# A change to a kernel

A Trainium2 kernel in raw Bass. Each change is traced through the code before it is run; then its result is given, and at the end why.

## The inputs

From the reference program:

~~~python
D_MODEL = 1024
BATCH = 1
SEQ = 256
DEPTH = 2
DEC_BATCH = 8
DEC_SEQ = 16
PAST_LEN = 256
CHUNK = 64
N_HEADS = 16
HEAD_DIM = D_MODEL // N_HEADS
D_FF = 2816
CONV_K = 31
N_A = DEPTH // 2
N_B = DEPTH - N_A
N_SUB = 3
ALPHA = float((2 * DEPTH) ** 0.25)
BETA = float((8 * DEPTH) ** -0.25)
Q_BLOCK = 128
LN_EPS = 1e-5
kernel_name = 'yoco_conformer_fox_stream_step'
_drawn_inputs = setup_inputs
def setup_inputs(seed: int = 0) -> dict:
    key = jax.random.key(seed)
    ks = jax.random.split(key, 40)
    n = lambda i, shape, s: jax.random.normal(ks[i], shape, jnp.float32) * s
    D = D_MODEL
    return {
        'x_prompt': n(0, (BATCH, SEQ, D), 1.0),
        'x_sample': n(1, (DEC_BATCH, DEC_SEQ, D), 1.0),
        'cache_conv': n(2, (N_A, DEC_BATCH, CONV_K - 1, D), 0.5),
        'cache_k': n(3, (DEC_BATCH, PAST_LEN, N_HEADS, HEAD_DIM), 1.0),
        'cache_v': n(4, (DEC_BATCH, PAST_LEN, N_HEADS, HEAD_DIM), BETA),
        'cache_logf': jax.nn.log_sigmoid(3.0 + n(5, (DEC_BATCH, PAST_LEN, N_HEADS), 1.0)),
        'c_prompt': n(6, (BATCH, D), 1.0),
        'c_sample': n(7, (DEC_BATCH, D), 1.0),
        'w_ada': n(8, (DEPTH, D, N_SUB * 3 * D), 0.1 * D ** -0.5),
        'b_ada': n(9, (DEPTH, N_SUB * 3 * D), 0.01),
        'ln_g': 1.0 + n(10, (DEPTH, N_SUB, D), 0.01),
        'ln_b': n(11, (DEPTH, N_SUB, D), 0.01),
        'ffn_w_gate': n(12, (DEPTH, 2, D, D_FF), D ** -0.5),
        'ffn_w_up': n(13, (DEPTH, 2, D, D_FF), D ** -0.5),
        'ffn_w_down': n(14, (DEPTH, 2, D_FF, D), BETA * D_FF ** -0.5),
        'pw1_w': n(15, (N_A, D, 2 * D), D ** -0.5),
        'pw1_b': n(16, (N_A, 2 * D), 0.01),
        'dw_w': n(17, (N_A, CONV_K, D), CONV_K ** -0.5),
        'dw_b': n(18, (N_A, D), 0.01),
        'conv_ln_g': 1.0 + n(19, (N_A, D), 0.01),
        'conv_ln_b': n(20, (N_A, D), 0.01),
        'pw2_w': n(21, (N_A, D, D), BETA * D ** -0.5),
        'pw2_b': n(22, (N_A, D), 0.01),
        'w_ada_kv': n(23, (D, 2 * D), 0.1 * D ** -0.5),
        'b_ada_kv': n(24, (2 * D,), 0.01),
        'w_k': n(25, (D, D), D ** -0.5),
        'w_v': n(26, (D, D), BETA * D ** -0.5),
        'w_f': n(27, (D, N_HEADS), D ** -0.5),
        'b_f': jnp.linspace(1.0, 6.0, N_HEADS, dtype=jnp.float32) + n(28, (N_HEADS,), 0.01),
        'w_q': n(29, (N_B, D, D), D ** -0.5),
        'w_o': n(30, (N_B, D, D), BETA * D ** -0.5),
    }
def setup_inputs(seed=0):
    import zlib
    import numpy as np
    out = dict(_drawn_inputs(seed))
    spreads = {}
    factors = {'cache_logf': 8.0,
     'b_ada': 3.721,
     'pw1_b': 5.351,
     'dw_b': 8.0,
     'conv_ln_g': 8.0,
     'conv_ln_b': 8.0,
     'pw2_b': 7.823,
     'b_ada_kv': 3.964}
    for name, (base, spread) in spreads.items():
        noise = np.random.default_rng([zlib.crc32(name.encode()), seed]).standard_normal(out[name].shape)
        drawn = base * np.exp(spread * noise) if base else spread * noise
        out[name] = __import__('jax').numpy.asarray(drawn.astype(out[name].dtype))
    for name, factor in factors.items():
        out[name] = (out[name] * factor).astype(out[name].dtype)
    return out
~~~

## The kernel

This version passes the check below. Parts that the changes do not touch are left out, as marked.

~~~python
from contextlib import ExitStack
import numpy as np
import concourse.bass as bass
from concourse import mybir
F32 = mybir.dt.float32
F32R = mybir.dt.float32r
ALU = mybir.AluOpType
ACT = mybir.ActivationFunctionType
AX = mybir.AxisListType
P = 128
D = 1024
KT = D // P
SEQ = 256
DB, DS = 8, 16
# ... lines 15 to 24 left out
NG = 1 + DB
# ... lines 26 to 28 left out
RING = 4
# ... lines 30 to 33 left out
U_FFN0 = 0
U_PW1 = U_FFN0 + FFN_UNITS
# ... lines 36 to 38 left out
U_V = U_K + KT
U_FFN2 = U_V + KT
U_Q = U_FFN2 + FFN_UNITS
U_O = U_Q + KT
U_FFN3 = U_O + KT
N_UNITS = U_FFN3 + FFN_UNITS
# ... lines 45 to 50 stand in the diff
    PAR["_end"] = (0, PAR["_end"][1] + n)
PAR["_end"] = (0, 0)
_par("ln_g", 7 * KT)
_par("ln_b", 7 * KT)
_par("cln_g", KT)
_par("cln_b", KT)
# ... lines 57 to 63 left out
PARTS = ((0, 1), (1, 1), (2, 2), (4, 2), (6, 2))
C_ID, C_ONES, C_SEL9, C_SELH, C_MP, C_MS, C_ONE = 0, 128, 256, 265, 521, 649, 665
N_CONST = 793
def build_program(nc, W, ADA, par_d, con_d, x_d, c_d, conv_d, kt_d, v_d, lf_d, wf_d,
                  y_o, kT_o, v_o, lf_o, conv_o, ncp_d, ncs_d):
    with ExitStack() as ctx:
        place = [(nc.sbuf_base + 31) // 32 * 32]
        def at(name, shape, offset, dt=F32):
            return nc.alloc_sbuf_tensor_at(name, shape, dt, offset=offset)
        def sb(name, shape, dt=F32):
            n = int(np.prod(shape[1:])) * 4
            o = place[0]
            place[0] += (n + 31) // 32 * 32
            return at(name, shape, o, dt)
        def sem(name):
            return ctx.enter_context(nc.semaphore(name))
        xa = sb("xa", [P, KT, T])
        z = sb("z", [P, KT, T])
        hH = sb("hH", [P, KT, T], F32R)
        hL = sb("hL", [P, KT, T], F32R)
# ... lines 84 to 87 left out
        hid = place[0]
        hidH = sb("hidH", [P, FT, T], F32R)
        hidL = sb("hidL", [P, FT, T], F32R)
        BLK = KT * T * 4
        land = at("land", [P, FIRST_CHUNKS, 2, 4, 256], hid)
        h32 = at("h32", [P, KT, T], hid + 3 * BLK)
        uP = at("uP", [P, KT, HIST + SEQ], hid)
        uS = at("uS", [P, KT, DB, HIST + DS], hid + KT * (HIST + SEQ) * 4)
        conv_st = at("conv_st", [P, KT, HIST * NG], hid + 2 * BLK)
# ... lines 97 to 106 left out
        hH_off = hH.manual_sbuf_range[0]
        lfS = at("lfS", [H, DB, NK], hH_off)
        lfP = at("lfP", [H, SEQ], hH_off + DB * NK * 4)
        hL_off = hL.manual_sbuf_range[0]
# ... lines 111 to 131 left out
        mods = sb("mods", [P, KT * N_VEC, NG])
# ... lines 133 to 135 left out
        Am = sb("Am", [P, 2, KT, NG])
        Bm = sb("Bm", [P, 2, KT, NG])
        Gm = sb("Gm", [P, 2, KT, NG])
# ... lines 139 to 159 left out
        assert place[0] <= nc.sbuf_usable_end, place[0] - nc.sbuf_usable_end
        ident = con[:, C_ID:C_ID + P]
        ones = con[:, C_ONES:C_ONES + P]
        bank = [ctx.enter_context(nc.psum_tensor(f"bank{i}", [P, 512], F32)) for i in range(8)]
        MEAN, VAR, ADB = bank[6], bank[4], bank[7]
        def pcol(name, c=0, n=1):
            a = PAR[name][0]
            return par[:, bass.ds(a + c, n)]
        par_in, wf_in, con_in, x_in, c_in, convc_in, lf_in, conv_out = (sem(n) for n in (
            "par_in", "wf_in", "con_in", "x_in", "c_in", "convc_in", "lf_in", "conv_out"))
        land_in = [sem(f"land_in{i}") for i in range(FIRST_CHUNKS)]
        w_in = [sem(f"w_in{i}") for i in range(RING)]
        w_hi = sem("w_hi")
        w_lo = sem("w_lo")
        w_used = sem("w_used")
        a_in = [sem(f"a_in{i}") for i in range(2)]
        a_mm, a_ev, a_tr, a_mod = (sem(n) for n in ("a_mm", "a_ev", "a_tr", "a_mod"))
        cact_ok, init_dve, init_pool = sem("cact_ok"), sem("init_dve"), sem("init_pool")
        z_ready = sem("z_ready")
        c_mm, cs_done, xc_done, xcp_done, y0_done = (sem(n) for n in (
            "c_mm", "cs_done", "xc_done", "xcp_done", "y0_done"))
        sq_done, sqs_done, ys_done, mean_ok, var_ok, msq_done = (sem(n) for n in (
            "sq_done", "sqs_done", "ys_done", "mean_ok", "var_ok", "msq_done"))
# ... lines 183 to 190 stand in the diff
        sg_done = [sem(f"sg_done{i}") for i in range(4)]
        prod = [sem(f"prod{i}") for i in range(4)]
        hidh = [sem(f"hidh{i}") for i in range(4)]
        hidl = [sem(f"hidl{i}") for i in range(4)]
        hist_ok, sig_done, u_done, tapP, tapS, convst_ok = (sem(n) for n in (
            "hist_ok", "sig_done", "u_done", "tapP", "tapS", "convst_ok"))
        diag_done, cv_mm, prod_done, pacc_done, fin1_done = (sem(n) for n in (
            "diag_done", "cv_mm", "prod_done", "pacc_done", "fin1_done"))
        silu_done = sem("silu_done")
        kf_done, vs_done, f_mm, lf_chain, lfe_done, lfg_done, ncum_done, lfo_done = (sem(n) for n in (
            "kf_done", "vs_done", "f_mm", "lf_chain", "lfe_done", "lfg_done", "ncum_done", "lfo_done"))
        kv_out, nc_out, fin_out = sem("kv_out"), sem("nc_out"), sem("fin_out")
        q_done, qp_done, qbd_done = sem("q_done"), sem("qp_done"), sem("qbd_done")
        kn_in = sem("kn_in")
        kp_in, vp_in, sk_in, sv_in = ([sem(f"{n}{i}") for i in range(2)] for n in ("kp_in", "vp_in", "sk_in", "sv_in"))
        om_done, o_mm = sem("om_done"), sem("o_mm")
        s_mm, nm_done, p_done, ri_done, pn_done, t_mm, pt_done, pv_mm, o_done = (sem(n) for n in (
            "s_mm", "nm_done", "p_done", "ri_done", "pn_done", "t_mm", "pt_done", "pv_mm", "o_done"))
        y_done = sem("y_done")
# ... lines 210 to 212 left out
        M_S0, M_S1, M_PW2, M_S2, M_KV, M_S3, M_S4, M_O, M_S5 = range(9)
        FFN_M = [M_S0, M_S2, M_S3, M_S5]
        FFN_U = [U_FFN0, U_FFN1, U_FFN2, U_FFN3]
# ... lines 216 to 232 left out
        def over_tokens(ap, k):
            return ap.unsqueeze(3).to_broadcast([P, k, DB, DS])
        block = ctx.enter_context(nc.Block())
        @block.sync
        def _(sp):
            def w_unit(n, slot, wait=True):
                if wait:
                    sp.wait_ge(w_lo, n - (RING - 1))
                sp.dma_start(raw[:, slot, :], W[n]).then_inc(w_in[slot], 16)
            def w_units(n, count, wait=True):
                for j in range(count):
                    w_unit(n + j, j % RING, wait)
            def ada_chunk(c):
                sp.wait_ge(a_mm, c)
                for j in range(2):
# ... lines 248 to 255 stand in the diff
                if na < 11:
                    with sp.Fori(na, 11) as i:
                        w_units(u + RING + RING * i, RING)
                if nd:
                    with sp.Fori(0, 2) as i:
                        for dd in range(4):
                            ada_chunk(c + na + 4 * i + dd)
                            for j in range(3):
                                w_unit(u + 48 + 12 * i + 3 * dd + j, (3 * dd + j) % RING)
                else:
                    with sp.Fori(0, 5) as i:
                        w_units(u + 48 + RING * i, RING)
# ... lines 268 to 277 stand in the diff
            sp.dma_start(conv_in[:], conv_d).then_inc(convc_in, 16)
            with sp.Fori(0, 4) as i:
                ada_chunk(CH_S1 + 2 * i)
                ada_chunk(CH_S1 + 2 * i + 1)
                w_units(U_PW1 + RING + RING * i, RING)
            w_units(U_PW2 + RING, RING)
# ... lines 284 to 287 left out
            w_units(U_K + RING, RING)
            sp.wait_ge(ncum_done, NG)
# ... lines 290 to 292 left out
            w_units(U_V, 3 * RING)
# ... lines 294 to 298 left out
            w_units(U_Q + RING, RING)
            sp.wait_ge(kv_out, 32)
            sp.wait_ge(nc_out, 48)
            sp.wait_ge(hl_done, 8 * M_S4 + 8)
            sp.wait_ge(xa_done, 5 * KT)
# ... lines 304 to 326 left out
            w_units(U_O, RING)
# ... lines 328 to 350 left out
            w_units(U_O + RING, RING)
# ... lines 352 to 358 left out
        def _(pool):
            g = nc.gpsimd
            g.memset(qbd[:], 0.0).then_inc(init_pool, 1)
            def center(n, q):
                pool.wait_ge(cs_done, n + 1)
                if q == 2:
                    pool.wait_ge(xa_done, KT * (n + (n == 0)))
                if q == 0:
                    g.tensor_tensor(z[:, 0, :], z[:, 0, :], cS[:], ALU.subtract).then_inc(y0_done, 1)
                else:
                    ks = slice(2 * q, 2 * q + 2)
                    g.tensor_tensor(xa[:, ks, :], xa[:, ks, :], cS[:].unsqueeze(1).to_broadcast([P, 2, T]),
                                    ALU.subtract).then_inc(xcp_done, 1)
            def add_tile(n, k):
                pool.wait_ge(z_ready, 2 + KT * n + k + 1)
                if k == 2:
                    g.tensor_tensor(zs[:], z[:, 1, :], z[:, 2, :], ALU.add).then_inc(ys_done, 1)
                elif k > 2:
                    pool.wait_ge(ys_done, 5 * n + k - 2)
                    g.tensor_tensor(zs[:], zs[:], z[:, k, :], ALU.add).then_inc(ys_done, 1)
            def add_square(n, k):
                pool.wait_ge(sq_done, KT * n + k + 1)
                if k == 1:
                    g.tensor_tensor(sqs[:], sqb[:, 0], sqb[:, 1], ALU.add).then_inc(sqs_done, 1)
                else:
                    pool.wait_ge(sqs_done, 6 * n + k - 1)
                    g.tensor_tensor(sqs[:], sqs[:], sqb[:, k % 2], ALU.add).then_inc(sqs_done, 1)
            def sums(n):
                for q in (0, 2, 3):
                    center(n, q)
                for k in range(1, KT - 1):
                    add_tile(n, k)
                    add_square(n, k)
# ... lines 392 to 400 stand in the diff
                        pool.wait_ge(x_in, 16)
                    dd = streams(dst[:, ks, SEQ:T])
                    g.tensor_tensor(dd, streams(z[:, ks, SEQ:T]),
                                    over_tokens(Am[:, mi % 2, ks, 1:NG], nk), ALU.mult).then_inc(hs1_done, nk)
                    pool.wait_ge(hs1_done, KT * mi + k0 + nk)
                    g.tensor_tensor(dd, dd, over_tokens(Bm[:, mi % 2, ks, 1:NG], nk), ALU.add)\
                        .then_inc(hs_done, nk)
            def residual(e):
                for k in range(KT):
                    c = e * KT + k
                    g.tensor_scalar(xa[:, k, :], z[:, k, :], gA[:, c:c + 1], bA[:, c:c + 1],
                                    ALU.mult, ALU.add).then_inc(xa_done, 1)
# ... lines 413 to 423 left out
            def add_products(d, j):
# ... lines 425 to 428 left out
                g.tensor_tensor(pacc[:, j], tprod[:, s0 % PRODS], tprod[:, (s0 + 1) % PRODS], ALU.add)\
                    .then_inc(pacc_done, 2)
                for t in range(2, TAPS_POOL):
                    pool.wait_ge(prod_done, g0 + t + 1)
                    pool.wait_ge(pacc_done, PRODS + g0 + t)
                    g.tensor_tensor(pacc[:, j], pacc[:, j], tprod[:, (s0 + t) % PRODS], ALU.add)\
# ... lines 435 to 461 left out
            pool.wait_ge(hl_done, 8 * M_KV + 8)
# ... lines 463 to 467 left out
            def pair_q(pr, s):
                for hh in range(2):
                    rows = slice(HD * hh, HD * hh + HD)
                    g.tensor_copy(qP[rows, s, hh, :], q32[rows, pr, 0:SEQ]).then_inc(qp_done, 1)
                    pool.wait_ge(qp_done, 2 * pr + hh + 1)
            def block_q(b, s):
                g.tensor_copy(knS[:, s], Kn[:, :, bass.ds(DS * b, DS)]).then_inc(qbd_done, 1)
                pool.wait_ge(qbd_done, 3 * b + 1)
                for hh in range(2):
                    rows = slice(HD * hh, HD * hh + HD)
# ... lines 478 to 502 left out
        def _(act):
            a = nc.scalar
            def refill(n, slot, wait_used=True):
                if wait_used:
                    act.wait_ge(w_used, n - (RING - 1))
                act.wait_ge(w_in[slot], landed(n, slot))
                a.activation(wH[:, slot, :], raw[:, slot, :], ACT.Copy).then_inc(w_hi, 1)
            def landed(n, slot):
                return 4 * n - 4 * slot + 16
# ... lines 512 to 519 stand in the diff
                op.then_inc(a_mod, 1)
            def shift(n):
                act.wait_ge(c_mm, n + 1)
                a.activation(cS[:], MEAN[:, 0:T], ACT.Copy, scale=float(KT)).then_inc(cs_done, 1)
            def square(n, k):
                if k == 0:
# ... lines 526 to 531 left out
            def mean_square(n, following=None):
                act.wait_ge(mean_ok, n + 1)
                a.activation(mS[:], MEAN[:, 0:T], ACT.Copy).then_inc(ms_done, 1)
                act.wait_ge(ms_done, n + 1)
                a.activation(msq[:], mS[:], ACT.Square).then_inc(msq_done, 1)
                act.wait_ge(vr_done, n + 1)
                a.activation(rstd[:], rstd[:], ACT.Sqrt, bias=eps[:, 0:1]).then_inc(sd_done, 1)
# ... lines 539 to 550 stand in the diff
                            for k in range(k0, k0 + nk):
                                a.activation(src[:, k, 0:SEQ], z[:, k, 0:SEQ], ACT.Identity,
                                             bias=Bm[:, mi % 2, k, 0:1], scale=Am[:, mi % 2, k, 0:1])\
                                    .then_inc(hp_done, 1)
# ... lines 555 to 560 stand in the diff
                    for j in range(2):
                        f, n = 2 * i + j, u + 4 * i + 2 * j
                        act.wait_ge(w_used, n + 1)
                        act.wait_ge(prod[fi], f + 1)
                        a.activation(sg[:, j, :], bank[2 * j][:, 0:T], ACT.Silu).then_inc(sg_done[fi], 1)
                        refill(n + RING, 2 * j)
                        refill(n + RING + 1, 2 * j + 1)
                        act.wait_ge(prod[fi], f + 3)
                        a.activation(hidH[:, f, :], tmp[:, j, :], ACT.Copy).then_inc(hidh[fi], 1)
                        if j == 0 and mods_of is not None:
                            ada_mods(mods_of)
                        if j == 1 and with_ada:
                            ada_evac(c + i)
                n_ln = FFN_LN[fi]
# ... lines 575 to 581 left out
                else:
                    ada_mods(c + na - 1)
                a.preload_act_table(ACT.Sqrt)
                for dd in range(KT):
                    for j in range(3):
                        m = 3 * dd + j
                        if fi < 3 or m < 20:
                            refill(u + 48 + m, m % RING)
                        if nd and j == 0:
                            ada_evac(c + na + dd)
                        if nd and j == 1:
                            ada_mods(c + na + dd)
                        if j == 1 and dd > 1:
                            square(n_ln, dd - 1)
                    if dd == 0:
                        shift(n_ln)
                    elif dd == 1:
                        square(n_ln, 0)
                square(n_ln, KT - 1)
                mean_square(n_ln, (ACT.Sigmoid, None, None, None)[fi])
            act.wait_ge(c_in, 16)
# ... lines 603 to 616 stand in the diff
            for i in range(4):
                for j in range(2):
                    d, n = 2 * i + j, U_PW1 + 4 * i + 2 * j
                    act.wait_ge(cv_mm, d + 1)
                    for t in range(TAPS_PE):
                        op = a.activation(diag[:, j, t, :], ident, ACT.Identity, scale=pcol("dw_w", CK * d + t))
                    op.then_inc(diag_done, 1)
                    ada_evac(CH_S1 + d)
                    act.wait_ge(w_used, n + 2)
                    act.wait_ge(u_done, d + 1)
                    a.activation(sg[:, j, :], bank[2 * j + 1][:, 0:T], ACT.Sigmoid,
                                 bias=pcol("pw1_b", KT + d)).then_inc(sig_done, 1)
                    refill(n + RING, 2 * j)
                    refill(n + RING + 1, 2 * j + 1)
                    act.wait_ge(u_done, 2 + d + 1)
                    if d == 2:
                        shift(1)
                    for t in range(TAPS_POOL):
                        k, slot = TAPS_PE + t, (TAPS_POOL * j + t) % PRODS
                        act.wait_ge(pacc_done, TAPS_POOL * d + t + 1)
                        w = pcol("dw_w", CK * d + k)
                        a.activation(tprod[:, slot, 0:SEQ], uP[:, d, k:k + SEQ], ACT.Identity, scale=w)
                        a.activation(tprod[:, slot, SEQ:T].rearrange("p (b t) -> p b t", b=DB),
                                     uS[:, d, :, k:k + DS], ACT.Identity, scale=w).then_inc(prod_done, 1)
                        if t == PRODS:
                            ada_mods(CH_S1 + d)
# ... lines 643 to 648 left out
            for k0, nk in PARTS:
                act.wait_ge(zn_done, KT * 1 + k0 + nk)
                for k in range(k0, k0 + nk):
                    a.activation(h32[:, k, :], z[:, k, :], ACT.Silu, bias=pcol("cln_b", k),
                                 scale=pcol("cln_g", k)).then_inc(silu_done, 1)
                act.wait_ge(silu_done, k0 + nk)
                a.activation(hH[:, k0:k0 + nk, :], h32[:, k0:k0 + nk, :], ACT.Copy).then_inc(hh_done, nk)
            def projected(u, n_ln):
                for d in range(KT):
                    refill(u + RING + d, d % RING)
                    if d == 0:
                        shift(n_ln)
# ... lines 661 to 666 left out
            split_h(M_S2, 2, h32, hH)
# ... lines 668 to 671 left out
            a.activation(lf_e[:], lf_e[:], ACT.Exp, scale=-1.0).then_inc(lfe_done, 1)
# ... lines 673 to 692 left out
            act.wait_ge(xa_done, 5 * KT)
# ... lines 694 to 715 left out
            def body(kind, i, with_ada=False, scores=True):
                for j in range(4):
                    if scores:
                        soft(kind, i, j)
                    before = earlier(kind, i, j - 2)
# ... lines 721 to 737 left out
            split_h(M_S5, 6, h32, hH)
            ffn(3)
            for k in range(KT):
                c = 6 * KT + k
                act.wait_ge(zn_done, KT * 6 + max(k + 1, 2 * (k // 2) + 2 if k > 1 else 0))
                op = a.activation(z[:, k, :], z[:, k, :], ACT.Identity, bias=pcol("ln_b", c), scale=pcol("ln_g", c))
# ... lines 744 to 746 left out
        def _(dve):
            v = nc.vector
            small = [0]
            def step(op):
                small[0] += 1
                op.then_inc(sm_done, 1)
                dve.wait_ge(sm_done, small[0])
            def refill(n, slot):
                dve.wait_ge(w_hi, n + 1)
                v.tensor_tensor(wL[:, slot, :], raw[:, slot, :], wH[:, slot, :].bitcast(F32), ALU.subtract)\
                    .then_inc(w_lo, 1)
            def center(n, k0, nk):
                dve.wait_ge(cs_done, n + 1)
                v.tensor_tensor(xa[:, k0:k0 + nk, :], xa[:, k0:k0 + nk, :],
                                cS[:].unsqueeze(1).to_broadcast([P, nk, T]), ALU.subtract).then_inc(xc_done, 1)
            def normalise(n, h=None):
                def mean_out(k0, nk):
                    ks = slice(k0, k0 + nk)
                    v.tensor_tensor(z[:, ks, :], z[:, ks, :],
                                    mS[:].unsqueeze(1).to_broadcast([P, nk, T]), ALU.subtract)\
                        .then_inc(zc_done, nk)
                def scaled(k0, nk):
                    ks = slice(k0, k0 + nk)
                    dve.wait_ge(zc_done, KT * n + k0 + nk)
                    v.tensor_tensor(z[:, ks, :], z[:, ks, :],
                                    rstd[:].unsqueeze(1).to_broadcast([P, nk, T]), ALU.mult).then_inc(zn_done, nk)
# ... lines 773 to 785 left out
                if h:
                    rest(*h, 0, 1)
                    rest(*h, 1, 1)
                mean_out(4, 2)
                scaled(4, 2)
                if h:
                    rest(*h, 2, 2)
                mean_out(6, 2)
                if h:
                    rest(*h, 4, 2)
# ... lines 796 to 801 stand in the diff
                shift, scale = mods[:, KT * vec:KT * vec + KT, :], mods[:, KT * vec + KT:KT * vec + 2 * KT, :]
                gg = pcol("ln_g", e * KT, KT).unsqueeze(2).to_broadcast([P, KT, NG])
                bb = pcol("ln_b", e * KT, KT).unsqueeze(2).to_broadcast([P, KT, NG])
                step(v.scalar_tensor_tensor(Am[:, mi % 2], scale, 1.0, gg, ALU.add, ALU.mult))
# ... lines 806 to 812 stand in the diff
            def rest(m, src, hi, lo, k0, nk):
                ks = slice(k0, k0 + nk)
                dve.wait_ge(hh_done, KT * m + k0 + nk)
                v.tensor_tensor(lo[:, ks, :], src[:, ks, :], hi[:, ks, :].bitcast(F32), ALU.subtract)\
                    .then_inc(hl_done, nk)
            def rest_h(m, src, hi, lo):
                for k0, nk in PARTS:
                    rest(m, src, hi, lo, k0, nk)
            def gate(r):
                vec = GATE_VEC[r]
                dve.wait_ge(a_mod, 4 * (vec + 1))
                v.tensor_scalar(Gm[:, r % 2], mods[:, KT * vec:KT * vec + KT, :], 1.0,
                                1.0 if r in (1, 4) else 0.5, ALU.add, ALU.mult).then_inc(gm_done, 1)
                dve.wait_ge(gm_done, r + 1)
            def add_residual(r, d, src, par2, bias=None):
# ... lines 828 to 832 left out
                if bias is None:
                    v.scalar_tensor_tensor(z[:, d, 0:SEQ], src[:, 0:SEQ], G[:, d, 0:1], xa[:, d, 0:SEQ],
                                           ALU.mult, ALU.add)
                    v.tensor_tensor(epS[:, par2].rearrange("p (b t) -> p b t", b=DB),
                                    src[:, SEQ:T].rearrange("p (b t) -> p b t", b=DB),
                                    G[:, d, 1:NG].unsqueeze(2).to_broadcast([P, DB, DS]), ALU.mult)\
                        .then_inc(ep1_done, 1)
                else:
                    v.tensor_scalar(z[:, d, 0:SEQ], src[:, 0:SEQ], bias, G[:, d, 0:1], ALU.add, ALU.mult)
                    v.scalar_tensor_tensor(epS[:, par2].rearrange("p (b t) -> p b t", b=DB),
                                           src[:, SEQ:T].rearrange("p (b t) -> p b t", b=DB), bias,
                                           G[:, d, 1:NG].unsqueeze(2).to_broadcast([P, DB, DS]),
                                           ALU.add, ALU.mult).then_inc(ep1_done, 1)
                dve.wait_ge(ep1_done, KT * r + d + 1)
                if bias is not None:
                    v.tensor_tensor(z[:, d, 0:SEQ], z[:, d, 0:SEQ], xa[:, d, 0:SEQ], ALU.add)
                v.tensor_tensor(z[:, d, SEQ:T], epS[:, par2], xa[:, d, SEQ:T], ALU.add).then_inc(z_ready, 1)
            def ffn(fi):
                u, (c, na, nd) = FFN_U[fi], FFN_ADA[fi]
                r, n_ln = FFN_SUB[fi], FFN_LN[fi]
                with dve.Fori(0, 11) as i:
                    for j in range(2):
                        f, n = 2 * i + j, u + 4 * i + 2 * j
                        dve.wait_ge(w_used, n + 2)
                        dve.wait_ge(sg_done[fi], f + 1)
                        v.tensor_tensor(tmp[:, j, :], sg[:, j, :], bank[2 * j + 1][:, 0:T], ALU.mult)\
                            .then_inc(prod[fi], 1)
                        refill(n + RING, 2 * j)
                        refill(n + RING + 1, 2 * j + 1)
                        dve.wait_ge(hidh[fi], f + 1)
                        v.tensor_tensor(hidL[:, f, :], tmp[:, j, :], hidH[:, f, :].bitcast(F32), ALU.subtract)\
                            .then_inc(hidl[fi], 1)
                gate(r)
                dve.wait_ge(xa_done, KT * (r + 1))
                for dd in range(KT):
                    for j in range(2):
                        m = 3 * dd + j
                        if fi < 3 or m < 20:
                            refill(u + 48 + m, m % RING)
# ... lines 872 to 874 left out
                    if dd == KT - 1:
                        for mi in PREP[r]:
                            prepare(mi)
# ... lines 878 to 880 left out
                    if fi < 3 or m < 20:
                        refill(u + 48 + m, m % RING)
                normalise(n_ln, NEXT_H[r])
            PREP = {0: [1], 1: [2], 2: [3, 4], 3: [5], 4: [6], 5: []}
            NEXT_H = {0: (M_S1, h32, hH, hL), 1: (M_S2, h32, hH, hL), 2: (M_KV, kv32, kvH, kvL),
                      3: (M_S4, h32, hH, hL), 4: (M_S5, h32, hH, hL), 5: None}
            dve.sem_inc(z_ready, 2)
            dve.sem_inc(u_done, 2)
            for fi in range(4):
                dve.sem_inc(prod[fi], 2)
            dve.wait_ge(par_in, 16)
            v.memset(eps[:], EPS)
# ... lines 893 to 904 stand in the diff
            dve.sem_inc(pacc_done, PRODS)
            def join(d, j):
                dve.wait_ge(cv_mm, 2 + d + 1)
                dve.wait_ge(tapP, TAPS_DVE * (d + 1))
                dve.wait_ge(tapS, TAPS_DVE * (d + 1))
                v.tensor_tensor(z[:, d, :], z[:, d, :], bank[4 + j][:, 0:T], ALU.add).then_inc(fin1_done, 1)
# ... lines 911 to 915 left out
                v.tensor_tensor(z[:, d, :], z[:, d, :], pacc[:, j], ALU.add).then_inc(z_ready, 1)
            def conv_body(i):
                for j in range(2):
# ... lines 919 to 921 left out
                    v.scalar_tensor_tensor(uP[:, d, HIST:], A[:, 0:SEQ], pcol("pw1_b", d), sg[:, j, 0:SEQ],
                                           ALU.add, ALU.mult)
                    v.scalar_tensor_tensor(uS[:, d, :, HIST:], A[:, SEQ:T].rearrange("p (b t) -> p b t", b=DB),
                                           pcol("pw1_b", d), sg[:, j, SEQ:T].rearrange("p (b t) -> p b t", b=DB),
                                           ALU.add, ALU.mult).then_inc(u_done, 1)
                    refill(n + RING, 2 * j)
                    refill(n + RING + 1, 2 * j + 1)
                    dve.wait_ge(u_done, 2 + d + 1)
                    dve.wait_ge(xa_done, KT + d + 1)
                    zP = z[:, d, 0:SEQ]
                    zS = z[:, d, SEQ:T].rearrange("p (b t) -> p b t", b=DB)
                    for t in range(TAPS_DVE):
                        k = TAPS_PE + TAPS_POOL + t
                        w = pcol("dw_w", CK * d + k)
                        sP, sS = uP[:, d, k:k + SEQ], uS[:, d, :, k:k + DS]
                        if t == 0:
                            v.tensor_scalar(zP, sP, w, pcol("dw_b", d), ALU.mult, ALU.add).then_inc(tapP, 1)
                            v.tensor_scalar(zS, sS, w, pcol("dw_b", d), ALU.mult, ALU.add).then_inc(tapS, 1)
                        else:
                            dve.wait_ge(tapP, TAPS_DVE * d + t)
                            v.scalar_tensor_tensor(zP, sP, w, zP, ALU.mult, ALU.add).then_inc(tapP, 1)
                            dve.wait_ge(tapS, TAPS_DVE * d + t)
                            v.scalar_tensor_tensor(zS, sS, w, zS, ALU.mult, ALU.add).then_inc(tapS, 1)
# ... lines 945 to 949 left out
            normalise(1, (M_PW2, h32, hH, hL))
            def projected(u, r, n_ln, with_bias):
                gate(r)
                dve.wait_ge(xa_done, KT * (r + 1))
                for d in range(KT):
                    if d == 1:
                        center(n_ln, 1, 1)
                    if d == KT - 1:
                        for mi in PREP[r]:
                            prepare(mi)
                    dve.wait_ge(w_used, u + d + 1)
                    add_residual(r, d, bank[d % RING], d % 2, bias=pcol("pw2_b", d) if with_bias else None)
                    refill(u + RING + d, d % RING)
# ... lines 963 to 971 left out
            v.scalar_tensor_tensor(lf_e[:], lf_m[:], -2.0, lf_l[:], ALU.mult, ALU.add).then_inc(lf_chain, 1)
# ... lines 973 to 977 left out
            for b in range(DB):
                v.tensor_tensor_scan(lfS[:, b, :], one_row.to_broadcast([H, NK]), lfS[:, b, :], 0.0,
                                     ALU.mult, ALU.subtract).then_inc(ncum_done, 1)
            v.tensor_tensor_scan(lfP[:], one_row.to_broadcast([H, SEQ]), lf_n[:, 0:SEQ], 0.0,
                                 ALU.mult, ALU.subtract).then_inc(ncum_done, 1)
# ... lines 983 to 1000 left out
            def norm(kind, i, j):
# ... lines 1002 to 1006 left out
                if kind == "p":
                    pr = prS[:, slot, 0:2 * w].rearrange("p (h w) -> p h w", h=2)
                    v.tensor_tensor(pr, pr, rin[:, slot, :].unsqueeze(2).to_broadcast([P, 2, w]), ALU.mult)\
                        .then_inc(pn_done, 1)
                else:
                    v.tensor_scalar(prS[:, slot, 0:w], prS[:, slot, 0:w], rin[:, slot, 0:1], None, ALU.mult)\
# ... lines 1013 to 1019 left out
            def out_stream(i, j):
                dve.wait_ge(o_mm, 4 * i + j + 1)
                for hh in range(2):
                    rows = slice(HD * hh, HD * hh + HD)
# ... lines 1024 to 1038 left out
            dve.wait_ge(xa_done, 5 * KT)
# ... lines 1040 to 1046 left out
            rest_h(M_O, z, hH, hL)
# ... lines 1048 to 1050 left out
        def _(pe):
# ... lines 1052 to 1054 left out
            def unit(n, slot, out, movH, movL, k0=0, nk=8, start=True, stop=True, ready=None):
                pe.wait_ge(w_lo, n + 1)
                for k in range(nk):
                    if ready is not None and k % 2 == 0:
                        pe.wait_ge(hl_done, KT * ready + k + 2)
                    for q, (w, m) in enumerate(((wH, movH), (wH, movL), (wL, movH))):
# ... lines 1061 to 1073 stand in the diff
                        pe.wait_ge(hl_done, KT * ready + k + 2)
                    for j in range(RING):
                        if k == 0:
                            pe.wait_ge(w_lo, n0 + j + 1)
                        three(j, k)
                pe.wait_ge(hl_done, KT * ready + KT)
                for j in range(RING):
                    three(j, KT - 2)
                    three(j, KT - 1).then_inc(w_used, 1)
            def ada_mm(c, tile, waits, bank=ADB, read=None):
                read = c if read is None else read
                if not isinstance(read, int) or read > 0:
                    pe.wait_ge(a_mod, read)
                for half in range(2):
                    waits(half)
                    for j in range(4):
                        op = mm(bank[32 * j:32 * j + 32, 0:256], cact[:, 4 * half + j, :], tile[:, half, j, :],
                                start=half == 0, stop=half == 1)
                op.then_inc(a_mm, 1)
            def ada_tr(c, bank=ADB):
                pe.wait_ge(a_ev, c + 1)
                for j in range(2):
                    op = mm(bank[:, 256 + 16 * j:256 + 16 * j + NG], adaS[:, P * j:P * j + P],
                            con[:, C_SEL9:C_SEL9 + NG], start=True, stop=True)
                op.then_inc(a_tr, 1)
            def ring_waits(c):
                return lambda half: pe.wait_ge(a_in[half], 16 * (c - FIRST_CHUNKS) + 16)
            def ada(c):
                ada_mm(c, araw, ring_waits(c))
                ada_tr(c)
            def shift(n):
                pe.wait_ge(z_ready, 2 + KT * n + 1)
                mm(MEAN[:, 0:T], ones, z[:, 0, :], start=True, stop=True).then_inc(c_mm, 1)
            def stats(n):
                pe.wait_ge(ys_done, 5 * (n + 1))
                mm(MEAN[:, 0:T], ones, zs[:], start=True, stop=False)
# ... lines 1110 to 1112 left out
                mm(MEAN[:, 0:T], ones, z[:, KT - 1, :], start=False, stop=True).then_inc(mean_ok, 1)
                pe.wait_ge(sq_done, KT * (n + 1))
                mm(VAR[:, 0:T], ones, sqb[:, 1], start=False, stop=True).then_inc(var_ok, 1)
            def ffn(fi):
                u, (c, na, nd) = FFN_U[fi], FFN_ADA[fi]
                m = FFN_M[fi]
                def gate_up(i, with_ada, turn_of=None):
                    for j in range(2):
                        f, n = 2 * i + j, u + 4 * i + 2 * j
                        pe.wait_ge(prod[fi], f + 1)
                        unit(n, 2 * j, bank[2 * j][:, 0:T], hH, hL)
                        unit(n + 1, 2 * j + 1, bank[2 * j + 1][:, 0:T], hH, hL)
                        if j == 0 and turn_of is not None:
# ... lines 1126 to 1132 stand in the diff
                if na < 11:
                    gate_up(na, False, c + na - 1)
                    with pe.Fori(na + 1, 11) as i:
                        gate_up(i, False)
                else:
                    ada_tr(c + na - 1)
                for dd in range(KT):
                    pe.wait_ge(z_ready, KT * FFN_LN[fi] + dd + 1)
                    for j, (k0, nk) in enumerate(DOWN_K):
                        n = u + 2 * FT + 3 * dd + j
                        pe.wait_ge(hidl[fi], k0 + nk)
                        unit(n, (3 * dd + j) % RING, bank[4 + dd % 2][:, 0:T], hidH, hidL, k0, nk,
                             start=j == 0, stop=j == 2)
                        if nd and j == 0:
                            ada_mm(c + na + dd, araw, ring_waits(c + na + dd))
                        if nd and j == 1:
                            ada_tr(c + na + dd)
                        if j == 0 and dd == 1:
                            shift(FFN_LN[fi])
# ... lines 1152 to 1162 stand in the diff
                pe.wait_ge(diag_done, d + 1)
                pe.wait_ge(z_ready, 2 + KT + d - 1)
                for t in range(TAPS_PE):
                    first, last = t == 0, t == TAPS_PE - 1
                    mm(bank[4 + j][:, 0:SEQ], diag[:, j, t, :], uP[:, d, t:t + SEQ], start=first, stop=last)
                for t in range(TAPS_PE):
# ... lines 1169 to 1172 left out
            def conv_body(i):
                for j in range(2):
                    d, n = 2 * i + j, U_PW1 + 4 * i + 2 * j
                    pe.wait_ge(u_done, d + 1)
                    unit(n, 2 * j, bank[2 * j][:, 0:T], hH, hL, ready=M_S1)
                    ada_mm(CH_S1 + d, araw, ring_waits(CH_S1 + d))
                    unit(n + 1, 2 * j + 1, bank[2 * j + 1][:, 0:T], hH, hL)
                    if d > 0:
                        taps(d - 1, 1 - j)
                    ada_tr(CH_S1 + d)
                    if d == 2:
                        shift(1)
# ... lines 1185 to 1189 left out
            def projected(u, n_ln, m):
                lead(u, hH, hL, m)
                for j in range(RING):
                    pe.wait_ge(z_ready, 2 + KT * n_ln + j + 1)
                    if j == 0:
                        shift(n_ln)
                    unit(u + RING + j, j, bank[j][:, 0:T], hH, hL)
# ... lines 1197 to 1200 left out
            for k in range(KT):
                if k % 2 == 0:
                    pe.wait_ge(hl_done, KT * M_KV + k + 2)
                op = mm(bank[6][0:H, 0:T], wf[:, k, :], kv32[:, k, :], start=k == 0, stop=k == KT - 1)
            op.then_inc(f_mm, 1)
            lead(U_K, kvH, kvL, M_KV)
# ... lines 1207 to 1209 left out
            for half in range(2):
                if half == 0:
                    pe.wait_ge(kf_done, KT)
                for j in range(RING):
                    n = U_V + RING * half + j
                    pe.wait_ge(w_lo, n + 1)
                    for t in range(3):
                        tok = slice(P * t, P * t + P)
                        for kk in range(2):
                            k = 2 * j + kk
                            for q, (h, w) in enumerate(((kvH, wH), (kvH, wL), (kvL, wH))):
                                op = mm(bank[3 * half + t][:, :], h[:, k, tok],
# ... lines 1222 to 1270 left out
            def values(kind, i, j):
# ... lines 1272 to 1289 left out
                else:
# ... lines 1291 to 1293 left out
                    for t in range(3):
                        rr = P if t < 2 else DS
                        for kk in range(4):
                            pair = slice(P * (4 * hf + kk), P * (4 * hf + kk) + P)
# ... lines 1298 to 1305 left out
            def body(kind, i, with_ada=False, new=True):
                for j in range(4):
# ... lines 1308 to 1316 left out
                    if with_ada and j == 2:
                        ada_mm(CH_S4 + i, araw, ring_waits(CH_S4 + i))
# ... lines 1319 to 1341 left out
        for q, (k0, nk) in enumerate(DOWN_K):
# ... lines 1343 to 1422 left out
~~~

## The check

Each version is built for the chip and then run in the instruction-level simulator with its race detector on. The run must end, and the outputs must be finite and agree with the reference within bounds. A version can fail by a data race, a semaphore race, a deadlock, NaN or inf, wrong values, a read of memory that it has not written, or a refusal by the build. The simulator fills memory that was never written with NaN and refuses most reads of bytes that still belong to an earlier tile.

## Change 1, to the kernel above

~~~diff
--- before.py
+++ after.py
@@ -45,6 +45,7 @@
 V_L0, V_KV, V_L1, N_VEC = 0, 9, 11, 20
 CHUNKS = 4 * N_VEC
 FIRST_CHUNKS = 8
+FIRST = (0, 4, 1, 5, 2, 6, 3, 7)
 PAR = {}
 def _par(name, n):
     PAR[name] = (PAR["_end"][1], n)
@@ -183,8 +184,8 @@
         ms_done, sd_done = sem("ms_done"), sem("sd_done")
         vr_done, rs_done, zc_done, zn_done, pc_done = (sem(n) for n in (
             "vr_done", "rs_done", "zc_done", "zn_done", "pc_done"))
-        ab_done, hp_done, hs1_done, hs_done, hh_done, hl_done, xa_done = (sem(n) for n in (
-            "ab_done", "hp_done", "hs1_done", "hs_done", "hh_done", "hl_done", "xa_done"))
+        ab0_done, ab_done, hp_done, hs1_done, hs_done, hh_done, hl_done, xa_done = (sem(n) for n in (
+            "ab0_done", "ab_done", "hp_done", "hs1_done", "hs_done", "hh_done", "hl_done", "xa_done"))
         sm_done = sem("sm_done")
         gm_done = sem("gm_done")
         ep1_done = sem("ep1_done")
@@ -248,8 +249,8 @@
                     sp.dma_start(araw[:, j], ADA[2 * c + j]).then_inc(a_in[j], 16)
             def ffn(fi):
                 u, (c, na, nd) = FFN_U[fi], FFN_ADA[fi]
-                if fi != 2:
-                    w_units(u, RING, wait=fi > 0)
+                if fi not in (0, 2):
+                    w_units(u, RING)
                 with sp.Fori(0, na) as i:
                     ada_chunk(c + i)
                     w_units(u + RING + RING * i, RING)
@@ -268,10 +269,12 @@
             sp.dma_start(craw[:], c_d).then_inc(c_in, 16)
             sp.dma_start(par[:], par_d).then_inc(par_in, 16)
             sp.dma_start(con[:], con_d).then_inc(con_in, 16)
-            for c in range(FIRST_CHUNKS):
-                sp.dma_start(land[:, c, 0], ADA[2 * c]).then_inc(land_in[c], 16)
-                sp.dma_start(land[:, c, 1], ADA[2 * c + 1]).then_inc(land_in[c], 16)
-            sp.dma_start(z[:], x_d).then_inc(x_in, 16)
+            for p, c in enumerate(FIRST):
+                for j in range(2):
+                    sp.dma_start(land[:, c, j], ADA[2 * c + j]).then_inc(land_in[c], 16)
+                if p == 1:
+                    sp.dma_start(z[:], x_d).then_inc(x_in, 16)
+                    w_units(U_FFN0, RING, wait=False)
             ffn(0)
             sp.dma_start(wf[:], wf_d).then_inc(wf_in, 16)
             sp.wait_ge(mean_ok, 1)
@@ -392,9 +395,12 @@
             def modulate(mi):
                 n, _, _, kv = MODS[mi]
                 dst = kv32 if mi in (3, 4) else h32
-                pool.wait_ge(ab_done, mi + 1)
+                if mi > 0:
+                    pool.wait_ge(ab_done, mi)
                 for k0, nk in PARTS:
                     ks = slice(k0, k0 + nk)
+                    if mi == 0:
+                        pool.wait_ge(ab0_done, k0 // 2 + 1)
                     if n >= 0:
                         pool.wait_ge(zn_done, KT * n + k0 + nk)
                     else:
@@ -512,8 +518,8 @@
             def ada_evac(c, bank=ADB):
                 act.wait_ge(a_mm, c + 1)
                 a.activation(adaS[:], bank[:, 0:256], ACT.Copy).then_inc(a_ev, 1)
-            def ada_mods(c, bank=ADB):
-                act.wait_ge(a_tr, c + 1)
+            def ada_mods(c, bank=ADB, place=None):
+                act.wait_ge(a_tr, (c if place is None else place) + 1)
                 for j in range(2):
                     op = a.activation(mods[:, 2 * c + j, :], bank[:, 256 + 16 * j:256 + 16 * j + NG], ACT.Identity,
                                       bias=pcol("b_ada", 2 * c + j))
@@ -539,12 +545,15 @@
                 if following is not None:
                     a.preload_act_table(following)
             def split_h(m, mi, src, dst):
-                if mi is not None:
-                    act.wait_ge(ab_done, mi + 1)
+                if mi:
+                    act.wait_ge(ab_done, mi)
                 for k0, nk in PARTS:
                     if mi is not None:
                         if mi == 0:
+                            if k0 > 0 and k0 % 2 == 0:
+                                first_mods(k0 // 2)
                             act.wait_ge(x_in, 16)
+                            act.wait_ge(ab0_done, k0 // 2 + 1)
                         elif mi != 4:
                             act.wait_ge(zn_done, KT * MODS[mi][0] + k0 + nk)
                         if mi != 4:
@@ -555,6 +564,13 @@
                         act.wait_ge(hp_done, KT * mi + k0 + nk)
                         act.wait_ge(hs_done, KT * mi + k0 + nk)
                     a.activation(dst[:, k0:k0 + nk, :], src[:, k0:k0 + nk, :], ACT.Copy).then_inc(hh_done, nk)
+                    if mi == 0 and k0 == 1:
+                        for n in range(RING):
+                            refill(n, n, wait_used=False)
+            def first_mods(pair):
+                for p in (2 * pair, 2 * pair + 1):
+                    ada_evac(p, (ADB, MEAN)[p % 2])
+                    ada_mods(FIRST[p], (ADB, MEAN)[p % 2], p)
             def ffn(fi):
                 u, (c, na, nd) = FFN_U[fi], FFN_ADA[fi]
                 def gate_up(i, with_ada, mods_of=None):
@@ -603,14 +619,8 @@
             a.activation(cact[:], craw[:], ACT.Silu).then_inc(cact_ok, 1)
             act.wait_ge(par_in, 16)
             act.wait_ge(con_in, 16)
-            for c in range(FIRST_CHUNKS):
-                ada_evac(c, (ADB, MEAN)[c % 2])
-                ada_mods(c, (ADB, MEAN)[c % 2])
-            for n in range(2):
-                refill(n, n, wait_used=False)
+            first_mods(0)
             split_h(M_S0, 0, h32, hH)
-            for n in range(2, RING):
-                refill(n, n, wait_used=False)
             ffn(0)
             split_h(M_S1, 1, h32, hH)
             act.wait_ge(hl_done, 8 * M_S1 + 8)
@@ -796,6 +806,15 @@
                 scaled(6, 2)
                 if h:
                     rest(*h, 6, 2)
+            def prepare_first(pair):
+                dve.wait_ge(a_mod, 2 * pair + 2)
+                ks = slice(2 * pair, 2 * pair + 2)
+                shift, scale = mods[:, 2 * pair:2 * pair + 2, :], mods[:, KT + 2 * pair:KT + 2 * pair + 2, :]
+                gg = pcol("ln_g", 2 * pair, 2).unsqueeze(2).to_broadcast([P, 2, NG])
+                bb = pcol("ln_b", 2 * pair, 2).unsqueeze(2).to_broadcast([P, 2, NG])
+                step(v.scalar_tensor_tensor(Am[:, 0, ks], scale, 1.0, gg, ALU.add, ALU.mult))
+                step(v.scalar_tensor_tensor(Bm[:, 0, ks], scale, 1.0, bb, ALU.add, ALU.mult))
+                v.tensor_tensor(Bm[:, 0, ks], Bm[:, 0, ks], shift, ALU.add).then_inc(ab0_done, 1)
             def prepare(mi):
                 _, e, vec, _ = MODS[mi]
                 dve.wait_ge(a_mod, 4 * (vec + 2))
@@ -806,7 +825,7 @@
                 step(v.scalar_tensor_tensor(Bm[:, mi % 2], scale, 1.0, bb, ALU.add, ALU.mult))
                 v.tensor_tensor(Bm[:, mi % 2], Bm[:, mi % 2], shift, ALU.add).then_inc(ab_done, 1)
             def modulate(mi):
-                dve.wait_ge(ab_done, mi + 1)
+                dve.wait_ge(ab_done, mi)
                 for k in range(KT):
                     v.tensor_scalar(kv32[:, k, 0:SEQ], z[:, k, 0:SEQ], Am[:, mi % 2, k, 0:1],
                                     Bm[:, mi % 2, k, 0:1], ALU.mult, ALU.add).then_inc(hp_done, 1)
@@ -893,12 +912,14 @@
             g0, b0 = PAR["ln_g"][0], PAR["ln_b"][0]
             v.tensor_scalar(gA[:], par[:, g0:g0 + 7 * KT], ALPHA, None, ALU.mult)
             v.tensor_scalar(bA[:], par[:, b0:b0 + 7 * KT], ALPHA, None, ALU.mult).then_inc(init_dve, 1)
-            prepare(0)
-            for n in range(2):
-                refill(n, n)
-            rest_h(M_S0, h32, hH, hL)
-            for n in range(2, RING):
-                refill(n, n)
+            for pair in range(KT // 2):
+                prepare_first(pair)
+                for k0, nk in PARTS:
+                    if k0 // 2 == pair:
+                        rest(M_S0, h32, hH, hL, k0, nk)
+                if pair == 0:
+                    for n in range(RING):
+                        refill(n, n)
             ffn(0)
             dve.wait_ge(hist_ok, 2)
             dve.sem_inc(cv_mm, 2)
@@ -1061,13 +1082,15 @@
                         op = mm(out, tile_w(w, slot, k), m[:, k0 + k, :],
                                 start=start and k == 0 and q == 0, stop=stop and k == nk - 1 and q == 2)
                 op.then_inc(w_used, 1)
-            def lead(n0, movH, movL, ready):
+            def lead(n0, movH, movL, ready, before={}):
                 def three(j, k):
                     for q, (w, m) in enumerate(((wH, movH), (wH, movL), (wL, movH))):
                         op = mm(bank[j][:, 0:T], tile_w(w, j, k), m[:, k, :],
                                 start=k == 0 and q == 0, stop=k == KT - 1 and q == 2)
                     return op
                 for k in range(KT - 2):
+                    if k in before:
+                        before[k]()
                     if k < 2:
                         pe.wait_ge(hl_done, KT * ready + k + 1)
                     elif k % 2 == 0:
@@ -1126,7 +1149,8 @@
                             ada_tr(turn_of)
                         if j == 1 and with_ada:
                             ada_mm(c + i, araw, ring_waits(c + i))
-                lead(u, hH, hL, m)
+                lead(u, hH, hL, m, {0: first_two_pairs, 2: lambda: first_pair(2),
+                                    4: lambda: first_pair(3)} if fi == 0 else {})
                 ada_mm(c, araw, ring_waits(c))
                 with pe.Fori(1, na) as i:
                     gate_up(i, True, c + i - 1)
@@ -1152,11 +1176,16 @@
                 stats(FFN_LN[fi])
             pe.wait_ge(con_in, 16)
             pe.wait_ge(cact_ok, 1)
-            for c in range(FIRST_CHUNKS + 1):
-                if c < FIRST_CHUNKS:
-                    ada_mm(c, land[:, c], lambda half, c=c: pe.wait_ge(land_in[c], 32), (ADB, MEAN)[c % 2], c - 1)
-                if c > 0:
-                    ada_tr(c - 1, (ADB, MEAN)[(c - 1) % 2])
+            def first_pair(pair):
+                for p in (2 * pair, 2 * pair + 1):
+                    c = FIRST[p]
+                    ada_mm(p, land[:, c], lambda half, c=c: pe.wait_ge(land_in[c], 32), (ADB, MEAN)[p % 2], p - 1)
+                    if p % 2:
+                        ada_tr(p - 1, (ADB, MEAN)[(p - 1) % 2])
+                ada_tr(p, (ADB, MEAN)[p % 2])
+            def first_two_pairs():
+                first_pair(0)
+                first_pair(1)
             ffn(0)
             def taps(d, j):
                 pe.wait_ge(u_done, 2 + d + 1)
~~~

### Trace

1. The hunks in order.
 - `FIRST = (0,4,1,5,2,6,3,7)` is added, and semaphore `ab0_done`.
 - SP: `ffn(0)` no longer loads units 0..3. The `land` DMAs follow `FIRST`, with `z` and units 0..3 after place 1.
 - Pool `modulate`: `ab_done >= mi` for mi > 0, and `ab0_done >= k0//2+1` for mi = 0.
 - ACT: `ada_mods` gains `place`. `split_h` takes the new waits, calls `first_mods`, and refills 0..3 after part k0 = 1. The start of the stream runs only `first_mods(0)`.
 - DVE: `prepare_first(pair)` works on two-tile slices of `Am[:,0]`/`Bm[:,0]`, `modulate` waits for `mi`, and `rest` and refills are interleaved.
 - PE: `lead` gains `before`, so the first eight chunks run inside `lead` of `ffn(0)`, on banks 7 and 6.

2. Does the permutation deliver the right columns? `ada_mods` writes `mods[:, 2*c + j]` with c = `FIRST[p]`. Pair 0 gives chunks 0 and 4, columns 0,1 and 8,9. Pair 3 gives chunks 3 and 7, columns 6,7 and 14,15. `prepare_first` reads shift at `2*pair` and scale at `KT + 2*pair`: 0..1 and 8..9 for pair 0, 6..7 and 14..15 for pair 3. The bias uses c as well. Its wait `a_mod >= 2*pair+2` is met by exactly the first 2, 4, 6, 8 places, all incremented by ACT in order. The columns match.

3. Does `prepare_first` use the right norm vector for mi = 0? It takes ln_g columns from 0, so e = 0 and vec = 0. The `MODS` table is left out. `par` holds seven norm vectors, the final one is read at `6 * KT`, and the chunks loaded first fill vecs 0 and 1, which the old `prepare(0)` needed with its `4*(vec+2)` bound at vec 0. e = 0 also fits `residual(e)` counting `xa_done` from KT. Shapes are [P,2,NG] on every operand, all SBUF.

4. `land` overlaps `h32`; is a chunk overwritten before PE reads it? T = 384, so BLK = 8*384*4 = 12288 and `h32` starts at hid+36864, ending at 49152. A chunk is 2*4*256*4 = 8192 bytes: chunk 4 is 32768..40960, chunk 5 is 40960..49152, chunk 6 starts at 49152. An `h32` tile is 1536 bytes. Tiles 0 and 1 lie in 36864..39936, inside chunk 4 only. Tile 2 is 39936..41472, crossing into chunk 5, and tiles 3..7 are in chunk 5.
 Tiles 0,1 are written after `ab0_done >= 1`, behind `a_mod >= 2`, and chunk 4 is place 1. Tiles 2.. need `ab0_done >= 2`, behind `a_mod >= 4`, and chunk 5 is place 3. Pool's sample columns use the same bounds. ACT's `ada_evac(p)` waited for `a_mm >= p+1`, so PE's reads have completed. Chunks 2, 6, 3, 7, still live then, do not meet `h32`. This order is just sufficient.

5. `hidH` and `hidL` also cover `land`. ACT enters `ffn(0)` after `first_mods(3)`, which waited for `a_tr >= 8`. DVE enters after `a_mod >= 8`. All chunk reads precede both.

6. PSUM reuse on PE. p=0: bank 7, no wait. p=1: bank 6, no wait. `ada_tr(0)` waits `a_ev >= 1`, `ada_tr(1)` waits `a_ev >= 2`. p=2: bank 7 with `read = 1`, so `a_mod >= 1`: ACT has finished place 0. p=3: bank 6 after `a_mod >= 2`. p=6: `a_mod >= 5`, where place 4 was the last user of bank 7. p=7: `a_mod >= 6`. The `lead` groups sit open in banks 0..3; the Trainium skill's PSUM page says a start flag clears bits only in the bank written (over its quadrants), so the interleaved starts in 6 and 7 leave the partial sums alone. After `lead`, `ada_mm(8)` waits `a_mod >= 8`, covering both banks before `MEAN` is used for sums.

7. Single `adaS`: ACT does evac(p), then `ada_mods(..., p)` waits `a_tr >= p+1`, then evac(p+1). PE's read of place p is complete before the overwrite. Passing `place` is essential: with c = 4 the wait would be 5, but place 1 waits for 2.

8. Is there a cycle across PE, ACT, DVE, Pool and SP? First: PE mm0, mm1, tr0, tr1 with ACT `first_mods(0)`; `a_mod` = 2. DVE pair 0 gives `ab0_done` = 1. Pool and ACT make tiles 0 and 1, with `hs_done` from Pool. DVE `rest` reaches `hl_done` 2.
 ACT refills 0..3 with no `w_used` wait; `landed(n,n)` is 16, and SP issued those DMAs with `wait=False`. DVE refills after them, then waits at `a_mod >= 4`.
 ACT goes to `first_mods(1)`: evac(2) needs `a_mm >= 3`, which PE issues inside `first_two_pairs` before any `lead` matmul. PE then needs `hl_done >= 1` and `w_lo >= 1..4`, all already independent of it.

9. Middle trip. At k = 2 PE runs `first_pair(2)`: `ada_tr(4)` waits `a_ev >= 5`, which ACT reaches at k0 = 4 after part (2,2), needing `ab0_done >= 2` and Pool only. Then PE waits `hl_done >= 4`. At k = 4 `first_pair(3)` needs ACT at k0 = 6, behind part (4,2) with `ab0_done >= 3`, behind `a_mod >= 6` from pair 2. Last, `hl_done >= 8` follows part (6,2). No wait runs back to a later PE instruction.

10. SP: `ada_chunk(8)` waits `a_mm >= 8`, reached at k = 4 of `lead`; the weights `lead` needs were issued earlier. The next unit 4 waits `w_lo >= 1`. For fi 1 and 3 the default wait is True, as `fi > 0` was. So nothing starves.

11. Renumbering of `ab_done`: `prepare(0)` is gone, so `prepare(1)` makes it 1. Pool, ACT (`if mi:`) and DVE `modulate` all wait for `mi`. With mi = 4 the count 4 is reached after `prepare(4)`. Left-out lines may hold another wait; none printed does.

12. `ab0_done` visibility: both `step` calls wait for `sm_done`, and the final add increments `ab0_done`, so Am and Bm slices are complete. Later pairs write other columns while pair 0 is read. `small` counts all eight extra-or-replaced steps at build time, with none inside a loop here.

13. Early `z` DMA and early refills: `z` readers in the changed code wait `x_in`. `raw`, `wH`, `wL` placement is left out, and aliasing with `land` cannot be checked. The old stream also issued unit DMAs unwaited behind the land DMAs, so for them it is the timing of the `raw`, `wH` and `wL` writes that is new. Python names: `first_pair` and `first_two_pairs` are bound before `ffn(0)` is called, and `first_mods` before `split_h` runs. `land_in[c]` still totals 32.

14. Weighing: no fault was found. The riskiest new access is the write of `h32` over unread `land` chunks, closed for Pool by `pool.wait_ge(ab0_done, k0 // 2 + 1)` and for ACT by the waits of its earlier `ada_evac` calls, together with chunks 4 and 5 at places 1 and 3. The remaining doubt lies in left-out placements and Pool's start. The version is expected to pass.

Verdict before the run: it passes the check (chance of passing: 87 in 100).

### Result

The version passed the check. It also gave the right result on a Trainium2 chip.

## Why change 1 passed

A near version deadlocked:

~~~text
DeadlockException: Deadlock detected!
simulate(): machine quiescent with 34 timeline(s) still parked — deadlock:
  core 0 I-13287: parked on SemWait { wait: SyncWait { sync_type: semaphore, id: 125, ant_name: Some("a_mm"), wait_mode: sem_ge_reg, wait_value: None, wait_reg: Some("SP_tmp_153") }, receive_overhead_ns: 0 }
  core 0 I-1416: parked on SemWait { wait: SyncWait { sync_type: semaphore, id: 151, ant_name: Some("ab0_done"), wait_mode: sem_ge_imm, wait_value: Some(1), wait_reg: None }, receive_overhead_ns: 8 }
[cut]
~~~

From that version to this one:

~~~diff
--- before.py
+++ after.py
@@ -808,5 +808,5 @@
                     rest(*h, 6, 2)
             def prepare_first(pair):
-                dve.wait_ge(a_mod, 4 * pair + 4)
+                dve.wait_ge(a_mod, 2 * pair + 2)
                 ks = slice(2 * pair, 2 * pair + 2)
                 shift, scale = mods[:, 2 * pair:2 * pair + 2, :], mods[:, KT + 2 * pair:KT + 2 * pair + 2, :]
~~~

The easiest place to break is the cycle that the change creates between DVE and ACT. ACT now runs only `first_mods(0)` before `split_h`. Each `ada_mods` call increments `a_mod` once, after its loop over `j`, so two places leave `a_mod` at 2. ACT reaches `first_mods(1)` only at part (2, 2), after the parts at k0 = 0 and 1, which wait for `ab0_done` at 1. That increment comes from `prepare_first(0)`, so its wait may ask for no more than 2. `dve.wait_ge(a_mod, 2 * pair + 2)` asks for 2, 4, 6 and 8, exactly what ACT has produced at each stage.

The near version asked for `4 * pair + 4`. Pair 0 then waits for 4 while ACT holds at 2. The message shows a wait parked on `ab0_done` with value 1. The wait on `a_mm` with a register of SP is likely `ada_chunk(8)`, wanting 8: PE stops in `first_pair(1)` after places 2 and 3, at `a_mm` 4, because `ada_tr(2)` needs ACT's next `ada_evac`. The message does not name the DVE wait; the one differing line does.

The deciding rule comes from the code: a wait may not exceed the increments its producer can make before it needs the waiter.

The other close place is `h32` over `land`. `FIRST` puts chunks 4 and 5 at places 1 and 3, consumed before the tiles over them are written.

The trace in hindsight. The forecast was right. Step 2 matched `2*pair+2` to the places done, and step 8 decided the case by running the first trip: `a_mod` = 2, then `ab0_done` = 1, then `first_mods(1)` at part (2, 2). Step 9 carried the same order through pairs 2 and 3. The recount gives 2, 4, 6 and 8 for `a_mod`, and chunk 4 at 32768..40960 against tiles 0 and 1 at 36864..39936, as the trace has it. Steps 3, 11 and 13 rested partly on left-out lines: the `MODS` table, other waits on `ab_done`, and the placement of `raw`, `wH` and `wL`. The pass settles these for the simulator, and the chip run separately gave the right result.

To carry over. When a preparation done once is split into stages that alternate between engines, check that each stage's wait asks for no more than its producer has incremented before it first waits on that stage's result, and run the first stage by hand.
